# A change to a kernel

A Trainium2 kernel in raw Bass. Each change is traced through the code before it is run; then its result is given, and at the end why.

## The inputs

From the reference program:

~~~python
D_MODEL = 1024
BATCH = 1
SEQ = 1024
DEPTH = 1
A_HEADS = 4
A_HEAD_DIM = 64
A_WIDTH = A_HEADS * A_HEAD_DIM
A_DECAY_LORA = 64
A_ICL_LORA = 64
A_GATE_LORA = 128
A_LN_EPS = 64e-5
B_HEADS = 4
B_HEAD_DIM = 64
B_WIDTH = B_HEADS * B_HEAD_DIM
B_CONV = 4
B_CHUNK = 128
C_Q_HEADS = 8
C_KV_HEADS = 2
C_HEAD_DIM = 64
C_WIDTH = C_Q_HEADS * C_HEAD_DIM
C_KV_WIDTH = C_KV_HEADS * C_HEAD_DIM
WINDOW = 128
C_BLOCK = 128
N_BRANCH = 3
N_GROUPS = 4
EXPERTS_PER_GROUP = 8
N_EXPERTS = N_GROUPS * EXPERTS_PER_GROUP
TOP_K = 2
D_EXPERT = 512
MOE_BLOCK = 128
EPS = 1e-6
ADA_GATE_INIT = 0.5
A_SIZES = (A_WIDTH, A_WIDTH, A_WIDTH, A_DECAY_LORA, A_ICL_LORA, A_GATE_LORA)
A_SHIFT_WIDTH = sum(A_SIZES)
REST_SIZES = (B_WIDTH, B_WIDTH, B_WIDTH, B_WIDTH, B_HEADS, B_HEADS,
              C_WIDTH, C_KV_WIDTH, C_KV_WIDTH, N_BRANCH * D_MODEL)
N_IN = A_SHIFT_WIDTH + sum(REST_SIZES)
kernel_name = 'hybrid_rwkv7_mlstm_swa_hmoe_block'
~~~

The reference program's inputs, by name, type and shape:

~~~text
x: float32 [1, 1024, 1024]
c: float32 [1, 1024]
w_ada: float32 [1, 1024, 6144]
b_ada: float32 [1, 6144]
norm1_g: float32 [1, 1024]
norm2_g: float32 [1, 1024]
w_in: float32 [1, 1024, 5896]
mu_a: float32 [1, 1024]
w0_a: float32 [1, 256]
w2_a: float32 [1, 64, 256]
a0_a: float32 [1, 256]
a2_a: float32 [1, 64, 256]
g2_a: float32 [1, 128, 256]
kk_a: float32 [1, 256]
ka_a: float32 [1, 256]
rk_a: float32 [1, 4, 64]
lnx_g_a: float32 [1, 256]
lnx_b_a: float32 [1, 256]
conv_w_b: float32 [1, 4, 512]
conv_b_b: float32 [1, 512]
bi_b: float32 [1, 4]
bf_b: float32 [1, 4]
hn_g_b: float32 [1, 4, 64]
qn_g_c: float32 [1, 64]
kn_g_c: float32 [1, 64]
sink_c: float32 [1, 8]
w_br_a: float32 [1, 256, 1024]
w_br_b: float32 [1, 256, 1024]
w_br_c: float32 [1, 512, 1024]
w_out: float32 [1, 1024, 1024]
w_rg: float32 [1, 1024, 4]
b_rg: float32 [1, 4]
w_re: float32 [1, 1024, 32]
b_re: float32 [1, 32]
w_e_in: float32 [1, 32, 1024, 1024]
w_e_out: float32 [1, 32, 512, 1024]
~~~

## The kernel

This version passes the check below. Parts that the changes do not touch are left out, as marked.

~~~python
import concourse.bass as bass
from concourse import mybir
from contextlib import ExitStack
T, D = 1024, 1024
P = 128
NT, KT = T // P, D // P
# ... lines 7 to 15 stand in the diff
def hybrid_block(nc, I, out, dram):
    f32, i32 = mybir.dt.float32, mybir.dt.int32
    ALU, ACT, AX = mybir.AluOpType, mybir.ActivationFunctionType, mybir.AxisListType.X
    ds, ts = bass.ds, bass.ts
    x1_d, xn_d, yslot_d, gates_d, ga_d, mp_d = dram
    ctx = ExitStack()
    with ctx:
        SB = ctx.enter_context(nc.sbuf_tensor("arena", [P, 52992], f32))[:, :]
        PS = [ctx.enter_context(nc.psum_tensor(f"bank{i}", [P, 512], f32))[:, :] for i in range(8)]
        sems = {}
        def sem(name):
            if name not in sems:
                sems[name] = ctx.enter_context(nc.semaphore(name))
            return sems[name]
        def view(off, *dims):
            n = 1
            for d in dims:
                n *= d
            v = SB[:, off:off + n]
            if len(dims) == 2:
                v = v.rearrange("p (a b) -> p a b", a=dims[0])
            if len(dims) == 3:
                v = v.rearrange("p (a b c) -> p a b c", a=dims[0], b=dims[1])
            return v
# ... lines 40 to 49 left out
        RING = [view(0, 8, 512), view(4096, 8, 512)]
        HT = view(8192, KT, T)
        PA = view(16384, 8, T)
        ADA = [view(16384, 8, 512), view(20480, 8, 512)]
# ... lines 54 to 56 left out
        QC = view(32768, 4, T)
        KC = view(36864, 9 * P)
# ... lines 59 to 74 left out
        ident, ones = small(P), small(P)
# ... lines 76 to 177 left out
        k_rn = [view(31744, T), view(36864, T)]
        MT = [HT[:, c] for c in range(8)]
        GA = [view(TMP0 + T * c, T) for c in range(6)] + [view(26624, T), view(27648, T)]
        YT = [PA[:, 0], PA[:, 1], QK[:, 0], QK[:, 1], QC[:, 0], QC[:, 1], QC[:, 2], QC[:, 3]]
        WO = [view(22528, 8, 512), view(18432, 8, 512)]
        o_x = [view(28672 + 1024 * i, D) for i in range(2)]
        o_n = [view(30720 + 1024 * i, D) for i in range(2)]
        gt1, gtb = view(36864, D), view(37888, D)
        o_hT = view(TMP0 + 1024, KT, P)
        o_sq = view(TMP0 + 2048, D)
        r_lg = view(TMP0 + 3072, NT, 36)
        r0_ = [TMP0 + 3072 + 288]
        def rtmp(*dims):
            n = 1
            for d in dims:
                n *= d
            v = view(r0_[0], *dims)
            r0_[0] += n
            assert r0_[0] <= TMP1 + 2056
            return v
        r_8 = [rtmp(NT) for _ in range(10)]
        r_g4 = [rtmp(NT, NG) for _ in range(3)]
        r_m1, r_m2 = rtmp(NT, NE), rtmp(NT, NE)
        r_em, r_t = rtmp(NT, NE), rtmp(NT, NE)
        r_nx, r_cum, r_ov, r_io = (rtmp(NE) for _ in range(4))
# ... lines 203 to 225 stand in the diff
            return ap.unsqueeze(2).to_broadcast([ap.shape[0], ap.shape[1], n])
        def mm(o, l, r, start=True, stop=True):
            return nc.tensor.matmul(o, l, r, start=start, stop=stop)
        V, A, G, E = nc.vector, nc.scalar, nc.gpsimd, nc.tensor
        TT, TS, STT = V.tensor_tensor, V.tensor_scalar, V.scalar_tensor_tensor
        w_in = I["w_in"][0].rearrange("(k p) n -> p k n", p=P)
        w_ada = I["w_ada"][0].rearrange("(k p) n -> p k n", p=P)
        w_out = I["w_out"][0].rearrange("(k p) n -> p k n", p=P)
        w_bra = I["w_br_a"][0].rearrange("(k p) n -> p k n", p=P)
        w_brb = I["w_br_b"][0].rearrange("(k p) n -> p k n", p=P)
        w_brc = I["w_br_c"][0].rearrange("(a i q) n -> a q i n", a=2, q=N)
        x_t = I["x"][0].rearrange("(t p) n -> t p n", p=P)
        out_t = out[0].rearrange("(t p) n -> t p n", p=P)
        x1_t = x1_d.rearrange("(t p) n -> t p n", p=P)
        xn_t = xn_d.rearrange("(t p) n -> t p n", p=P)
        ys_b = yslot_d.rearrange("(b p) n -> b p n", p=P)
        OFF_QK, OFF_VO, OFF_IF, OFF_QC, OFF_KC, OFF_G = 1024, 1536, 2048, 2056, 2568, 2824
        def as_rows(ap):
            while len(ap.shape) > 1:
                ap = ap[0] if ap.shape[0] == 1 else ap.rearrange("a b -> (a b)")
            return ap.rearrange("(k p) -> k p", p=P)
        vec_rows, n = [], 0
        for name in ("b_ada", "norm1_g", "norm2_g", "mu_a", "w0_a", "a0_a", "kk_a", "ka_a", "rk_a", "conv_b_b", "conv_w_b", "c"):
            src = as_rows(I[name])
            vec_rows.append((vrow[n:n + src.shape[0], :], src))
            n += src.shape[0]
        for k, name in enumerate(("qn_g_c", "kn_g_c")):
            for a in range(2):
                vec_rows.append((vrow[n + k:n + k + 1, N * a:N * a + N], I[name]))
# ... lines 255 to 285 left out
        def _(sp):
# ... lines 287 to 289 left out
            def ada(i):
# ... lines 291 to 294 left out
                dst, loaded = (RING[i - 2], s_slot[i - 2]) if i in (2, 3) else (ADA[i % 2], sem(f"wide_in{i % 2}"))
                sp.dma_start(dst, w_ada[:, :, 512 * i:512 * i + 512]).then_inc(loaded, 16)
            def weights(r):
# ... lines 298 to 303 left out
                for dst, src in slot_loads(r):
                    sp.dma_start(dst, src).then_inc(s_slot[r % 2], 16)
# ... lines 306 to 320 left out
            def columns(dst, o, c):
                sp.dma_start(dst, w_in[:, :, ds(o + P * c, P)]).then_inc(sem("fill_w"), 16)
# ... lines 323 to 331 left out
            def first_gate(c):
                sp.wait_ge(sem("ga_out"), 2 * c)
                sp.dma_start(ga_d[ds(c - 1, 1)].rearrange("o p n -> (o p) n"), ga_o).then_inc(sem("part_st"), 16)
# ... lines 335 to 338 left out
            def weights_c(c):
                columns(FW, OFF_G + 2 * D, c)
                for a in range(2):
                    sp.dma_start(FWC[64 * a:64 * a + 64], w_brc[a, :, :, ds(P * c, P)]).then_inc(sem("fill_w"), 16)
            def weights_b(c):
                sp.dma_start(FWB, w_in[:, :, ds(OFF_G + D + P * c, P)]).then_inc(sem("fill_wb"), 16)
                sp.dma_start(FBB, w_brb[:, :, ds(P * c, P)]).then_inc(sem("fill_wb"), 16)
# ... lines 346 to 349 left out
            def part(c):
                sp.wait_ge(sem("m_added"), 2 * c)
                sp.dma_start(mp_d[ds(c - 1, 1)].rearrange("o p n -> (o p) n"), mp).then_inc(sem("part_st"), 16)
# ... lines 353 to 362 left out
            for c in range(KT):
# ... lines 364 to 368 left out
                sp.dma_start(WO[j], w_out[:, :, 512 * j:512 * j + 512]).then_inc(sem("merge_w"), 16)
            sp.wait_ge(sem("row_out"), 16 * 4)
# ... lines 371 to 378 stand in the diff
                    sp.wait_ge(sem("o_norm"), t - 1)
                    sp.wait_ge(sem("o_ss"), t - 1)
                sp.dma_start(o_x[t % 2], x_t[t]).then_inc(sem(f"rows_in{t % 2}"), 16)
            def expert_weights(e, s, first):
                if not first:
                    sp.wait_ge(sem("win_used"), e - 1)
                for j in range(2):
                    if first:
                        sp.wait_ge(sem("o_mm" if e else "m_pair"), 16)
                    sp.dma_start(WE[s][j], I["w_e_in"][0, ds(e, 1), 512 * j:512 * j + 512, :]
# ... lines 389 to 393 left out
                sp.dma_start(WE[s][2], I["w_e_out"][0, ds(e, 1)]
# ... lines 395 to 404 left out
            n_extra = sp.value_load(i_ex[0:1, NX:NX + 1], min_val=0, max_val=NX)
# ... lines 406 to 421 left out
        def _(pool):
            chain = [0]
            def link(ins):
                chain[0] += 1
                ins.then_inc(sem("pool_step"), 1)
                pool.wait_ge(sem("pool_step"), chain[0])
# ... lines 428 to 446 left out
            for q in range(7):
# ... lines 448 to 451 left out
                link(G.affine_select(out=v, in_=v, compare_op=ALU.is_ge, fill=0.0, base=0,
                                     pattern=[[-2 * n, m], [0, n]], channel_multiplier=1))
                link(G.affine_select(out=v, in_=v, compare_op=ALU.is_gt, fill=0.0, base=n,
# ... lines 455 to 457 left out
            link(G.affine_select(out=dist, in_=dist, compare_op=ALU.is_ge, fill=BIG, base=P,
                                 pattern=[[0, 2], [-1, 2 * P]], channel_multiplier=1))
            link(G.affine_select(out=dist, in_=dist, compare_op=ALU.is_gt, fill=BIG, base=0,
                                 pattern=[[0, 2], [1, 2 * P]], channel_multiplier=-1))
            link(G.memset(dist[:, 0, 0:P], BIG))
            link(G.memset(KC[:, 0:P], 0.0))
# ... lines 464 to 466 left out
            link(G.memset(RAW[1][:, 0:3], 0.0))
            link(G.iota(i_tok, pattern=[[P, NT]], base=0, channel_multiplier=1))
            G.memset(eps24, 1e-24).then_inc(sem("setup_pool"), 1)
            pool.wait_ge(sem("x_used"), NT)
            for b in range(NE, NB):
                pool.dma_start(ys_b[b].rearrange("p (a n) -> p a n", a=8), KC[:, 0:P].unsqueeze(1).to_broadcast([P, 8, P]))\
                    .then_inc(sem("slots_zero"), 16)
            pool.wait_ge(sem("c_normed"), 5)
            def attn(c, first=False):
                if not first:
                    pool.wait_ge(sem("c_scores"), c)
                G.tensor_copy(c_k, KC[:, ds(P * c, 2 * P)])
# ... lines 479 to 485 left out
            def mlstm(c, first=False):
# ... lines 487 to 490 left out
                G.tensor_copy(b_v[:, :, 0:64], VO[:, ds(c, 1), 0:256].rearrange("p o (h n) -> p (o h) n", h=H))\
                    .then_inc(sem("mix_staged"), 1)
                pool.wait_ge(sem("b_exp"), c + 1)
                G.tensor_tensor(b_e, b_e, U.unsqueeze(1).to_broadcast([P, H, P]), ALU.mult).then_inc(sem("b_masked"), 1)
# ... lines 495 to 497 left out
            pool.wait_ge(sem("slots_zero"), 16 * NX)
            pool.wait_ge(sem("a_prep"), 1)
            def tmix(c, first=False):
# ... lines 501 to 504 left out
                for q in range(7):
# ... lines 506 to 511 left out
                    G.tensor_tensor(a_lo[q % 2], a_sm[:, :, 0, :], lvl[:, q, :].unsqueeze(1).to_broadcast([P, H, P]),
# ... lines 513 to 519 left out
            for n in range(16):
                c, hs = n // 2, slice(512 * (n % 2), 512 * (n % 2) + 512)
# ... lines 522 to 528 left out
            G.iota(r_iP, pattern=[[1, P]], base=0, channel_multiplier=0, allow_small_or_imprecise_dtypes=True)\
# ... lines 530 to 533 left out
            def gather(e, s, wait):
                G.tensor_copy(i_ix[s], i_tab[:, ds(e, 1)]).then_inc(sem("ix_set"), 1)
                pool.wait_ge(sem("ix_set"), e + 1)
# ... lines 537 to 544 stand in the diff
            with pool.Fori(1, NE // 2) as i:
                for s in range(2):
                    pool.wait_ge(sem(f"xs{s}_in"), 16 * i)
                    gather(2 * i + s, s, True)
            n_extra = pool.value_load(i_ex[0:1, NX:NX + 1], min_val=0, max_val=NX)
            pool.wait_ge(sem("xs_used"), NE)
            with pool.If(n_extra > 0):
                with pool.Fori(0, NX) as j:
                    with pool.If(n_extra > j):
                        pool.wait_ge(sem("extra_go"), j + 1)
# ... lines 555 to 562 stand in the diff
            with pool.Else():
                pool.nop()
            pool.wait_ge(sem("slots_zero"), 16 * NX)
            pool.wait_ge(sem("extra_end"), 1)
            for t in range(NT):
                if t >= 4:
                    pool.wait_ge(sem("f_sum"), t - 3)
                for k, ix in enumerate((i_s1, i_s2)):
                    pool.indirect_dma_start(out=f_y[t % 4][k], out_offset=None, in_=yslot_d,
                                            in_offset=bass.IndirectOffsetOnAxis(ap=ix[:, t:t + 1], axis=0))\
                        .then_inc(fy_in[t % 4][0], 16)
        @block.tensor
        def _(pe):
            pe.wait_ge(sem("setup_pool"), CONSTS)
            pe.wait_ge(sem("vecs_in"), 16 * len(vec_rows))
            E.transpose(PS[7][:, 0:NV], vrow[0:NV, :], ident[0:NV, 0:NV]).then_inc(sem("vecs_T"), 1)
            def ada_row(i):
                pe.wait_ge(s_slot[0] if i else sem("wide_in0"), 16)
                for k in range(KT):
                    ins = mm(PS[7 - i][0:1, :], cond[:, k:k + 1], (RING[0] if i else ADA[0])[:, k, :], k == 0, k == KT - 1)
# ... lines 583 to 806 left out
            def tmix(c, first=False):
# ... lines 808 to 816 left out
                for h in range(H):
                    a, p = h % 2, h // 2
                    rows = slice(64 * a, 64 * a + 64)
                    ar = a_ar[rows, p].rearrange("p a n -> p (a n)")
                    mm(PS[2 + h][:, 0:256], a_bk[rows, p, 0, :], ar)
                    mm(PS[2 + h][:, 256:512], a_bk[rows, p, 1, :], ar).then_inc(sem("a_scores"), 1)
# ... lines 823 to 859 left out
                for h in range(H):
                    a, p = h % 2, h // 2
                    rows = slice(64 * a, 64 * a + 64)
                    mm(PS[3][rows, ts(p, P)], a_WU[:, h, 0:N], a_sm[:, h, 1, :])
                    ins = mm(PS[4][rows, ts(p, N)], a_WU[:, h, 0:N], a_tok[:, 0, ts(h, N)])
                for h in range(H):
                    a, p = h % 2, h // 2
                    rows = slice(64 * a, 64 * a + 64)
# ... lines 868 to 878 left out
                for h in range(H):
                    a, p = h % 2, h // 2
                    rows = slice(64 * a, 64 * a + 64)
# ... lines 882 to 905 left out
            def router(t):
                pe.wait_ge(sem("o_norm"), t + 1)
                for k in range(KT):
                    ins = E.transpose(PS[4 + k // 4][:, ts(k % 4, P)], o_n[t % 2][:, ts(k, P)], ident)
# ... lines 910 to 914 left out
                for k in range(KT):
                    ins = mm(PS[6][:, 0:36], o_hT[:, k, :], wr[:, k, :], k == 0, k == KT - 1)
                ins.then_inc(sem("r_mm"), 1)
            for t in range(NT):
                for j in range(2):
                    if t >= 2:
                        pe.wait_ge(sem("o_out"), 2 * (t - 2) + j + 1)
                    for k in range(KT):
                        ins = mm(PS[2 * (t % 2) + j], MT[k][:, ts(t, P)], WO[j][:, k, :], k == 0, k == KT - 1)
# ... lines 924 to 928 left out
            members = r_t.rearrange("p t e -> p (t e)")
# ... lines 930 to 933 left out
            for n in range(2 * NT):
                ins = mm(PS[7][:, 256:256 + NBP], r_hot[n % 2][:, n // 2, :], r_in[n % 2][:, n // 2, :], n == 0, n == 2 * NT - 1)
            ins.then_inc(sem("r_rank"), 1)
# ... lines 937 to 958 stand in the diff
                if lo:
                    pe.wait_ge(sem("e_act"), e)
# ... lines 961 to 964 left out
            def close(e, s, i):
                pe.wait_ge(sem("e_hT"), e + 1)
# ... lines 967 to 971 left out
            pe.wait_ge(sem("e_xT"), 1)
# ... lines 973 to 975 left out
            pe.wait_ge(sem("e_xT"), 2)
# ... lines 977 to 979 left out
            with pe.Fori(1, NE // 2) as i:
# ... lines 981 to 983 left out
                pe.wait_ge(sem("e_xT"), e + 1)
                xT(e + 1, 1)
                close(e - 1, 1, i - 1)
                pe.wait_ge(sem("y_out"), 2 * (e - 1))
                second(1)
                step(e + 1, 1, True, i)
                with pe.If(i < NE // 2 - 1):
                    pe.wait_ge(sem("xs0_in"), 16 * i + 32)
                    pe.wait_ge(sem("e_xT"), e + 2)
# ... lines 993 to 996 left out
                pe.wait_ge(sem("y_out"), 2 * e)
                second(0)
            pe.wait_ge(sem("e_act"), NE)
            hT()
            close(NE - 1, 1, NE // 2 - 1)
            pe.wait_ge(sem("y_out"), 2 * (NE - 1))
            second(1)
            n_extra = pe.value_load(i_ex[0:1, NX:NX + 1], min_val=0, max_val=NX)
            with pe.If(n_extra > 0):
                with pe.Fori(0, NX) as j:
                    with pe.If(n_extra > j):
                        pe.wait_ge(sem("extra_xs"), 16 * j + 16)
                        pe.wait_ge(sem("extra_w"), 48 * j + 48)
                        pe.wait_ge(sem("e_xT"), NE + j)
                        xT(0, 1)
                        pe.wait_ge(sem("e_xT"), NE + j + 1)
                        pe.wait_ge(sem("e_act"), NE + j)
                        first(1, 0)
                        first(1, 1).then_inc(sem("win_used"), 1)
                        pe.wait_ge(sem("e_act"), NE + j + 1)
                        hT()
                        pe.wait_ge(sem("e_hT"), NE + j + 1)
                        pe.wait_ge(sem("y_out"), 2 * (NE + j))
# ... lines 1020 to 1025 left out
        def _(act):
            chain = [0]
            def link(ins):
                chain[0] += 1
                ins.then_inc(sem("act_step"), 1)
                act.wait_ge(sem("act_step"), chain[0])
            for dst, src in vec_rows:
                act.dma_start(dst, src).then_inc(sem("vecs_in"), 16)
            for dst, src in smalls:
                act.dma_start(dst, src).then_inc(sem("small_in"), 16)
            act.wait_ge(sem("setup_dve"), VECS)
            A.activation(cond, cond, ACT.Silu).then_inc(sem("setup_act"), 1)
            act.wait_ge(sem("setup_pool"), CONSTS)
            def squares(t):
# ... lines 1040 to 1043 left out
                A.activation(ss[:, t:t + 1], ss[:, t:t + 1], ACT.Sqrt, scale=1.0 / D, bias=EPS).then_inc(sem("x_ss"), 1)
            for t in range(4):
                squares(t)
            for n in range(2):
                act.wait_ge(sem("ada_sum"), n + 1)
                A.activation(ada_r[n][0:1, :], PS[7 - 2 * n][0:1, :], ACT.Copy).then_inc(sem("setup_act"), 1)
# ... lines 1050 to 1072 left out
            def c_tile(dst, i):
# ... lines 1074 to 1078 left out
                for half in range(2):
                    act.wait_ge(sem("proj_out"), g[0] - 1 + half)
                    A.activation(c_sq[:, ts(half, 512)], dst[:, ts(half, 512)], ACT.Square).then_inc(sem("c_sq"), 1)
            def row(n):
# ... lines 1083 to 1085 left out
                A.activation(rowb[0:1, :], PS[7][0:1, :], ACT.Copy).then_inc(sem("row"), 1)
                act.wait_ge(sem("row"), n + 1)
                act.dma_start(gates_d[n // 2:n // 2 + 1, ts(n % 2, 512)], rowb[0:1, :]).then_inc(sem("row_out"), 16)
# ... lines 1089 to 1106 left out
            def silu_qk(i):
                act.wait_ge(sem("b_conv"), i + 1)
                A.activation(QK[:, i], QK[:, i], ACT.Silu).then_inc(sem("b_silu"), 1)
# ... lines 1110 to 1127 left out
            def attn(c):
# ... lines 1129 to 1134 left out
                A.activation(c_pT[:, 4:8, :], PS[3], ACT.Copy).then_inc(sem("c_pT_out_a"), 1)
                act.wait_ge(sem("mix_yT"), c + 1)
                A.activation(QC[:, :, ts(c, P)], PS[0].rearrange("p (i n) -> p i n", i=4), ACT.Copy).then_inc(sem("mix_done"), 1)
# ... lines 1138 to 1142 left out
            def mlstm(c, first=False):
# ... lines 1144 to 1146 left out
                A.activation(b_k, QK[:, 2:4, ts(c, P)], ACT.Copy, scale=N ** -0.5).then_inc(sem("b_k"), 1)
                act.wait_ge(sem("b_scores"), c + 1)
                A.activation(b_kt, PS[3][:, 0:256], ACT.Copy).then_inc(sem("b_kt"), 1)
# ... lines 1150 to 1154 left out
                A.activation(ga_o[:, 0:512], PS[5], ACT.Copy).then_inc(sem("ga_out"), 1)
                root(b_ms, c + 1)
                act.wait_ge(sem("fill"), F_B + 2 * c + 2)
                A.activation(ga_o[:, 512:1024], PS[6], ACT.Copy).then_inc(sem("ga_out"), 1)
# ... lines 1159 to 1190 left out
            def tmix(c, first=False):
# ... lines 1192 to 1198 left out
                A.activation(a_sg, PA[:, 7, ts(c, P)], ACT.Copy).then_inc(sem("a_sg"), 1)
# ... lines 1200 to 1202 left out
                A.activation(a_tok[:, 1:3, :], PS[1].rearrange("p (a n) -> p a n", a=2), ACT.Copy).then_inc(sem("a_tok"), 1)
                gate(c, 0, first)
                for q in range(1, 7):
                    act.wait_ge(sem("a_A1"), 7 * c + q + 1)
                    A.activation(a_A1, PS[2].rearrange("p (h n) -> p h n", h=H), ACT.Copy).then_inc(sem("a_A1s"), 1)
# ... lines 1208 to 1210 left out
                A.activation(a_AZ[:, :, N:P], PS[5][:, 0:256].rearrange("p (h n) -> p h n", h=H), ACT.Copy).then_inc(sem("a_Zs"), 1)
                gate(c, 2, first)
                act.wait_ge(sem("a_WU"), c + 1)
                A.activation(a_WU, PS[2].rearrange("p (h n) -> p h n", h=H), ACT.Copy).then_inc(sem("a_WUs"), 1)
# ... lines 1215 to 1217 left out
                A.activation(PA[:, 0:2, ts(c, P)], PS[0][:, 0:256].rearrange("p (a n) -> p a n", a=2), ACT.Copy)\
# ... lines 1219 to 1222 left out
            for c in range(KT):
                act.wait_ge(m_in[c % 4][0], m_in[c % 4][1] + 32 * (c // 4) + 32)
                A.activation(GA[c], GA[c], ACT.Sigmoid).then_inc(sem("m_sg"), 1)
            for t in range(NT):
                act.wait_ge(sem("o_x1"), t + 1)
# ... lines 1228 to 1231 left out
                A.activation(ss[:, t:t + 1], ss[:, t:t + 1], ACT.Sqrt, scale=1.0 / D, bias=EPS).then_inc(sem("o_ss"), 1)
# ... lines 1233 to 1235 left out
                for k in range(4):
                    ins = A.activation(o_hT[:, k, :], PS[4][:, ts(k, P)], ACT.Identity, scale=sc2[:, k:k + 1], bias=sh2[:, k:k + 1])
                ins.then_inc(sem("o_hT_a"), 1)
            for n, v in enumerate((r_g4[1].rearrange("p a b -> p (a b)"), r_8[5])):
                act.wait_ge(sem("r_arg"), n + 1)
                A.activation(v, v, ACT.Exp).then_inc(sem("r_exp"), 1)
            act.wait_ge(sem("router_dve"), SLOTS_KNOWN)
# ... lines 1243 to 1262 stand in the diff
            hT_out(0)
            silu(1)
            xT_out(2, 0)
# ... lines 1266 to 1277 left out
                    act.nop()
                store(e, 0)
# ... lines 1280 to 1286 stand in the diff
            with act.If(n_extra > 0):
                with act.Fori(0, NX) as j:
                    with act.If(n_extra > j):
                        xT_out(NE + j, 1)
# ... lines 1291 to 1298 stand in the diff
            with act.Else():
                act.nop()
# ... lines 1301 to 1303 left out
                act.dma_start(out_t[t], f_x[t]).then_inc(sem("rows_st0"), 16)
            act.wait_ge(sem("rows_st0"), 64 + 16 * NT)
        @block.vector
        def _(dve):
            chain = [0]
            dsem = sem("dve_step")
            def link(ins):
                chain[0] += 1
                ins.then_inc(dsem, 1)
                dve.wait_ge(dsem, chain[0])
# ... lines 1314 to 1329 left out
            def norm(t):
# ... lines 1331 to 1333 left out
                TS(XB[t % 4], XB[t % 4], r, None, ALU.mult).then_inc(sem("x_norm"), 1)
# ... lines 1335 to 1368 left out
            def c_norm(i):
                dst = QC[:, i] if i < 4 else KC[:, P:]
# ... lines 1371 to 1399 left out
            STT(g48(g_ax), gif[:, :, 4:8], -1.0, gif[:, :, 4:8], ALU.mult, ALU.max).then_inc(sem("gates_dve"), 1)
            dve.wait_ge(sem("gates_act"), G_LN)
            STT(g48(g_lf), gif[:, :, 4:8], 0.0, g48(g_t), ALU.min, ALU.subtract).then_inc(sem("gates_dve"), 1)
# ... lines 1403 to 1410 left out
            TS(g_D[0:32, :], ident[0:32, 0:32], g_cm[0:32, 127:128], None, ALU.mult).then_inc(sem("gates_dve"), 1)
# ... lines 1412 to 1424 left out
            TS(g_mr[0:32, :], g_cm[0:32, :], g_mc[0:32, 0:1], None, ALU.max).then_inc(sem("gates_dve"), 1)
# ... lines 1426 to 1430 left out
            def attn(c, row):
# ... lines 1432 to 1462 left out
                STT(pa, pa, mu[:, ds(c, 1)], RAW[0][:, 3:3 + T], ALU.mult, ALU.add).then_inc(sem("a_shift"), 1)
# ... lines 1464 to 1473 left out
            def mlstm(c):
                lk = body_link(11, c, begin=chain0)
                dve.wait_ge(sem("mix_staged"), NT + c + 1)
                TT(b_wv, b_v, bc(g_w[:, ts(c, 4)], 65), ALU.mult).then_inc(sem("b_wv"), 1)
# ... lines 1478 to 1494 left out
                for h in range(H):
                    a, p = h % 2, h // 2
                    rows = slice(64 * a, 64 * a + 64)
# ... lines 1498 to 1512 left out
                TT(b_hh, b_hh, VO[:, ds(c, 1), 256:512].rearrange("p o (h n) -> p (o h) n", h=H), ALU.mult).then_inc(sem("mix_y"), 1)
# ... lines 1514 to 1520 left out
            for p in range(2):
# ... lines 1522 to 1525 left out
                TS(KK[:, p], PA[:, 2 + p], kkc[:, p:p + 1], None, ALU.mult).then_inc(sem("a_kk"), 1)
                dve.wait_ge(sem("a_kk"), p + 1)
            dve.wait_ge(sem("slots_zero"), 16 * NX)
            tmp = RAW[0][:, 516:1028]
            for q in range(4):
# ... lines 1531 to 1534 left out
                TS(k_rn[p][:, hs], PS[4 + q], 1e-24, None, ALU.max).then_inc(sem("root_asked"), 1)
# ... lines 1536 to 1543 left out
            def gated(c, n, first=False):
# ... lines 1545 to 1550 left out
                dst = mp[:, ts(n, 512)] if n < 2 else m_t
                TT(dst, m_sg[n % 2], PS[7], ALU.mult).then_inc(sem("m_prod"), 1)
            def tmix(c, first=False):
# ... lines 1554 to 1558 left out
                TT(a_sgt, a_sgt, CS[:, :, ds(c + 1, 1), 64].rearrange("p a o -> p (a o)"), ALU.add).then_inc(sem("a_nb"), 1)
# ... lines 1560 to 1595 left out
                for h in range(H):
                    a, p = h % 2, h // 2
                    rows = slice(64 * a, 64 * a + 64)
# ... lines 1599 to 1605 left out
                lk(V.tensor_reduce(out=a_m4, in_=a_y, axis=AX, op=ALU.add))
                lk(TS(a_m4, a_m4, -1.0 / N, None, ALU.mult))
                lk(TT(a_y, a_y, bc(a_m4, N), ALU.add))
                lk(TT(a_y2, a_y, a_y, ALU.mult))
                lk(V.tensor_reduce(out=a_t4, in_=a_y2, axis=AX, op=ALU.add))
                root_by_act(TS(a_t4, a_t4, 1.0 / N, A_EPS, ALU.mult, ALU.add), ROOT_A + 1 + c)
                lk(V.reciprocal(a_t4, a_t4))
                lk(TT(a_y, a_y, bc(a_t4, N), ALU.mult))
# ... lines 1614 to 1618 left out
                lk(TT(a_y2, a_tok[:, 2, :].rearrange("p (h n) -> p h n", h=H), bc(a_bon, N), ALU.mult))
# ... lines 1620 to 1628 left out
            for n in range(16):
                dve.wait_ge(sem("m_pair"), n + 1)
                dve.wait_ge(sem("m_sg"), 4 * NT + n // 2 + 1)
                ga = GA[n // 2][:, ts(n % 2, 512)]
# ... lines 1633 to 1639 stand in the diff
                for k in range(4, 8):
                    ins = TS(o_hT[:, k, :], PS[5][:, ts(k - 4, P)], sc2[:, k:k + 1], sh2[:, k:k + 1], ALU.mult, ALU.add)
                ins.then_inc(sem("o_hT_v"), 1)
                dve.wait_ge(sem("r_mm"), t + 1)
                TT(r_lg[:, t, :], PS[6][:, 0:36], br, ALU.add).then_inc(sem("r_lg"), 1)
            for t in range(NT):
# ... lines 1646 to 1652 left out
                TT(o_x[t % 2], o_x[t % 2], o_n[t % 2], ALU.add).then_inc(sem("o_x1"), 1)
# ... lines 1654 to 1656 left out
                TS(o_n[t % 2], o_x[t % 2], r, None, ALU.mult).then_inc(sem("o_norm"), 1)
# ... lines 1658 to 1664 left out
            gmx, gsum, gi, l1, l2, te, w1, w2, s1, s2 = r_8
            gl = r_lg[:, :, 0:4]
            link(V.tensor_reduce(out=gmx, in_=gl, axis=AX, op=ALU.max))
            TT(r_g4[1], gl, bc(gmx, 4), ALU.subtract).then_inc(sem("r_arg"), 1)
            i4 = r_i4.unsqueeze(1).to_broadcast([P, NT, NG])
            i32_ = r_io.unsqueeze(1).to_broadcast([P, NT, NE])
            link(TT(r_g4[0], gl, bc(gmx, 4), ALU.is_lt))
            link(STT(r_g4[0], r_g4[0], 99.0, i4, ALU.mult, ALU.add))
            link(V.tensor_reduce(out=gi, in_=r_g4[0], axis=AX, op=ALU.min))
            link(TT(r_g4[2], i4, bc(gi, 4), ALU.not_equal))
            em4 = r_em.rearrange("p t (g e) -> p t g e", g=NG)
            for g in range(NG):
                ins = STT(em4[:, :, g, :], bc(r_g4[2][:, :, g], 8), -BIG, r_lg[:, :, 4 + 8 * g:12 + 8 * g], ALU.mult, ALU.add)
            link(ins)
            def best(l, m):
                link(V.tensor_reduce(out=l, in_=r_em, axis=AX, op=ALU.max))
                link(TT(r_t, r_em, bc(l, NE), ALU.is_lt))
                link(STT(r_t, r_t, 99.0, i32_, ALU.mult, ALU.add))
                link(V.tensor_reduce(out=te, in_=r_t, axis=AX, op=ALU.min))
                link(TT(m, i32_, bc(te, NE), ALU.is_equal))
            best(l1, r_m1)
            link(STT(r_em, r_m1, -2 * BIG, r_em, ALU.mult, ALU.add))
            best(l2, r_m2)
            TT(r_t, r_m1, r_m2, ALU.add).then_inc(sem("router_dve"), 1)
# ... lines 1689 to 1691 left out
            link(V.tensor_reduce(out=gsum, in_=r_g4[1], axis=AX, op=ALU.add))
            link(TS(w2, te, 1.0, None, ALU.add))
            link(TT(gsum, gsum, w2, ALU.mult))
            link(V.reciprocal(w1, gsum))
            link(TT(w2, w1, te, ALU.mult))
            dve.wait_ge(sem("r_rank"), 1)
            for t in range(NT):
# ... lines 1699 to 1727 stand in the diff
                ins = TS(r_ex[:, j, :], r_cum, float(j), None, ALU.is_le)
            link(ins)
            link(V.tensor_reduce(out=r_exs[:, 0:NX], in_=r_ex, axis=AX, op=ALU.add))
            link(TS(r_exs[:, 0:NX], r_exs[:, 0:NX], float(NE - 1), None, ALU.min))
            link(V.tensor_copy(r_exs[:, NX:NX + 1], r_cum[:, NE - 1:NE]))
            link(V.tensor_copy(i_ex, r_exs))
            dve.wait_ge(sem("r_rank"), 2)
# ... lines 1735 to 1760 stand in the diff
                    with dve.If(n_extra > j):
                        dve.wait_ge(sem("extra_go"), j + 1)
                        activate(NE + j)
                        y_out(NE + j, 0, None)
# ... lines 1765 to 1769 left out
            for t in range(NT):
                y0, y1 = f_y[t % 4]
                dve.wait_ge(fy_in[t % 4][0], fy_in[t % 4][1] + 32 * (t // 4) + 32)
                link(STT(f_x[t], y0, w1[:, t:t + 1], f_x[t], ALU.mult, ALU.add))
                STT(f_x[t], y1, w2[:, t:t + 1], f_x[t], ALU.mult, ALU.add).then_inc(sem("f_sum"), 1)
def kernel(**inputs):
# ... lines 1776 to 1779 left out
    arrays, I = {}, {}
    for name, a in inputs.items():
        a = np.ascontiguousarray(a)
        arrays[f"in_{name}"] = a
        I[name] = nc.dram_tensor(f"in_{name}", a.shape, mybir.dt.from_np(a.dtype), kind="ExternalInput").ap()
    f32, i32 = mybir.dt.float32, mybir.dt.int32
    out = nc.dram_tensor("out_0", (1, T, D), f32, kind="ExternalOutput").ap()
    dram = [nc.dram_tensor(n, s, d, kind="Internal").ap() for n, s, d in (
        ("x1", (T, D), f32), ("xnorm", (T, D), f32), ("y_slots", (NB * P, D), f32),
        ("gate_rows", (2, D), f32),
        ("first_gate", (KT, P, T), f32), ("merged_part", (KT, P, T), f32))]
    hybrid_block(nc, I, out, dram)
    r = run_bass_kernel_spmd(nc, [arrays], core_ids=[0])
    return r.results[0]["out_0"]
~~~

## The check

Each version is built for the chip and then run in the instruction-level simulator with its race detector on. The run must end, and the outputs must be finite and agree with the reference within bounds. A version can fail by a data race, a semaphore race, a deadlock, NaN or inf, wrong values, a read of memory that it has not written, or a refusal by the build. The simulator fills memory that was never written with NaN and refuses most reads of bytes that still belong to an earlier tile.

## Change 1, to the kernel above

~~~diff
--- before.py
+++ after.py
@@ -7,9 +7,11 @@
 H, N = 4, 64
 CH = 8
 NG, NE, TOPK, DE = 4, 32, 2, 512
-NX = (T * TOPK - 1) // P
+CAP = 96
+NX = (T * TOPK - 1) // CAP
 NB = NE + NX
-NBP = 48
+NBP = 56
+QT = 32
 EPS, A_EPS = 1e-6, 64e-5
 KAPPA = 0.6065306597126334
 BIG = 1e30
@@ -203,23 +205,23 @@
         r_i4 = rtmp(NG)
         r_ex = rtmp(NX, NE)
         r_iP, r_tok = rtmp(P), rtmp(NT)
-        r_pos, r_blk = [rtmp(NT), rtmp(NT)], [rtmp(NT), rtmp(NT)]
+        r_p, r_div = [rtmp(2, NT) for _ in range(3)], rtmp(2, NT)
         r_hot = [view(26624, NT, P), view(27648, NT, P)]
-        r_in = [rtmp(NT, NBP), rtmp(NT, NBP)]
+        r_in = [view(28672, NT, NBP), view(29184, NT, NBP)]
         r_pre, r_rk = rtmp(NT + 1, NE), rtmp(NT, NE)
         r_exs = rtmp(NX + 1)
         sb_i = ctx.enter_context(nc.sbuf_tensor("ints", [P, 160], i32))[:, :]
         i_tok, i_s1, i_s2 = (sb_i[:, 8 * k:8 * k + 8] for k in range(3))
         i_tab = sb_i[:, 40:40 + NBP]
-        i_ex = sb_i[:, 88:88 + NX + 1]
-        i_hi, i_lo = sb_i[:, 104:112], sb_i[:, 112:120]
+        i_ex = sb_i[:, 100:100 + NX + 1]
         i_ix = [sb_i[:, 152:153], sb_i[:, 153:154], sb_i[:, 154:155]]
         WE = [[view(12288 * s + 4096 * j, 4, 1024) for j in range(3)] for s in range(2)]
         e_xs = [view(24576, D), view(25600, D)]
-        e_xT = [view(26624, KT, P), view(27648, KT, P)]
-        e_h, e_hT, e_g = view(32768, DE), view(33280, 4, P), view(33792, DE)
-        e_y = [view(34304, D), view(35328, D)]
-        gt2, gt2b = view(38912, D), e_y[1]
+        e_xT = [view(26624, KT, CAP), view(27648, KT, CAP)]
+        e_h, e_hT, e_g = view(32768, 3, P), view(33280, 4, CAP), view(33792, 3, P)
+        e_y = [view(34304, 768), view(35328, 768)]
+        E_GU = [PS[3], PS[4], PS[7]]
+        gt2, gt2b = view(38912, 768), e_y[1]
         f_x = [view(1024 * t, D) for t in range(NT)]
         f_y = [[view(12288 + 2048 * i, D), view(12288 + 2048 * i + 1024, D)] for i in range(4)]
         def bc(ap, n):
@@ -371,8 +373,10 @@
             sp.dma_start(gt1, gates_d[0:1, :].to_broadcast([P, D])).then_inc(sem("gate_in"), 16)
             sp.dma_start(gtb, I["b_ada"][:, 2 * D:3 * D].to_broadcast([P, D])).then_inc(sem("gate_in"), 16)
             sp.wait_ge(sem("m_added"), 2 * NT + 2)
-            sp.dma_start(gt2, gates_d[1:2, :].to_broadcast([P, D])).then_inc(sem("gt2_in"), 16)
-            sp.dma_start(gt2b, I["b_ada"][:, 5 * D:6 * D].to_broadcast([P, D])).then_inc(sem("gt2_in"), 16)
+            for dst, src in ((gt2, gates_d[1:2, :]), (gt2b, I["b_ada"][:, 5 * D:6 * D])):
+                sp.dma_start(dst[0:CAP, :], src[:, 0:768].to_broadcast([CAP, 768])).then_inc(sem("gt2_in"), 16)
+                for t in range(3):
+                    sp.dma_start(dst[CAP:P, ts(t, 256)], src[:, 768:D].to_broadcast([QT, 256])).then_inc(sem("gt2_in"), 16)
             for t in range(NT):
                 if t >= 2:
                     sp.wait_ge(sem(f"rows_st{t % 2}"), 16 * (t // 2))
@@ -537,8 +541,8 @@
                 if wait:
                     pool.wait_ge(sem("xs_used"), e - 1)
                 pool.sem_inc(sem("gather_go"), 1)
-                pool.indirect_dma_start(out=e_xs[s], out_offset=None, in_=xn_d,
-                                        in_offset=bass.IndirectOffsetOnAxis(ap=i_ix[s], axis=0))\
+                pool.indirect_dma_start(out=e_xs[s][0:CAP], out_offset=None, in_=xn_d,
+                                        in_offset=bass.IndirectOffsetOnAxis(ap=i_ix[s][0:CAP], axis=0))\
                     .then_inc(sem(f"xs{s}_in"), 16)
             gather(0, 0, False)
             gather(1, 1, False)
@@ -555,8 +559,8 @@
                         G.tensor_copy(i_ix[2], i_tab[:, ds(NE + j, 1)]).then_inc(sem("ix_set"), 1)
                         pool.wait_ge(sem("ix_set"), NE + 1 + j)
                         pool.sem_inc(sem("gather_go"), 1)
-                        pool.indirect_dma_start(out=e_xs[1], out_offset=None, in_=xn_d,
-                                                in_offset=bass.IndirectOffsetOnAxis(ap=i_ix[2], axis=0))\
+                        pool.indirect_dma_start(out=e_xs[1][0:CAP], out_offset=None, in_=xn_d,
+                                                in_offset=bass.IndirectOffsetOnAxis(ap=i_ix[2][0:CAP], axis=0))\
                             .then_inc(sem("extra_xs"), 16)
                     with pool.Else():
                         pool.nop()
@@ -937,22 +941,33 @@
             pe.wait_ge(sem("router_dve"), SLOTS_KNOWN)
             def xT(e, s):
                 for k in range(KT):
-                    ins = E.transpose(PS[k // 4][:, ts(k % 4, P)], e_xs[s][:, ts(k, P)], ident)
+                    ins = E.transpose(PS[k // 4][:, ts(k % 4, CAP)], e_xs[s][0:CAP, ts(k, P)], ident[0:CAP, 0:CAP])
                 ins.then_inc(sem("xs_used"), 1)
             def first(s, j):
-                for u in range(2):
-                    for k in range(4):
-                        ins = mm(PS[3 + u], e_xT[s][:, 4 * j + k, :], WE[s][j][:, k, ts(u, DE)], j == 0 and k == 0, j == 1 and k == 3)
+                for k in range(4):
+                    w = WE[s][j][:, k, :].rearrange("p (h q n) -> p h q n", h=2, q=4)
+                    for r in range(3):
+                        for c in range(4):
+                            t, q = (c, r) if c < 3 else (r, 3)
+                            ins = mm(E_GU[r][32 * c:32 * c + 32, 0:256].rearrange("p (h n) -> p h n", h=2),
+                                     e_xT[s][:, 4 * j + k, ts(t, QT)], w[:, :, q, :],
+                                     j == 0 and k == 0, j == 1 and k == 3)
                 return ins
             def hT():
-                for k in range(4):
-                    ins = E.transpose(PS[2][:, ts(k, P)], e_h[:, ts(k, P)], ident)
+                for q in range(3):
+                    E.transpose(PS[2][:, ts(q, CAP)], e_h[0:CAP, q, :], ident[0:CAP, 0:CAP])
+                for t in range(3):
+                    ins = E.transpose(PS[2][:, ds(3 * CAP + QT * t, QT)], e_h[CAP:P, t, :], ident[CAP:P, CAP:P])
                 ins.then_inc(sem("hT"), 1)
             def second(s):
-                for u in range(2):
+                for r in range(3):
                     for k in range(4):
-                        ins = mm(PS[5 + u], e_hT[:, k, :], WE[s][2][:, k, ts(u, 512)], k == 0, k == 3)
-                    ins.then_inc(sem("y"), 1)
+                        for c in range(4):
+                            t, q = (c, r) if c < 3 else (r, 3)
+                            ins = mm(PS[5 + r // 2][32 * c:32 * c + 32, ts(r % 2, 256)], e_hT[:, k, ts(t, QT)],
+                                     WE[s][2][:, k, ts(q, 256)], k == 0, k == 3)
+                    if r:
+                        ins.then_inc(sem("y"), 1)
             def step(e, s, lo, i):
                 pe.wait_ge(sem(f"win{s}_in"), 32 * i + 32)
                 pe.wait_ge(sem("e_xT"), e + 1)
@@ -1243,20 +1258,27 @@
             def xT_out(e, s):
                 act.wait_ge(sem("xs_used"), e + 1)
                 for k in range(KT):
-                    ins = A.activation(e_xT[s][:, k, :], PS[k // 4][:, ts(k % 4, P)], ACT.Identity,
+                    ins = A.activation(e_xT[s][:, k, :], PS[k // 4][:, ts(k % 4, CAP)], ACT.Identity,
                                        scale=sc2[:, k:k + 1], bias=sh2[:, k:k + 1])
                 ins.then_inc(sem("e_xT"), 1)
             def hT_out(e):
                 act.wait_ge(sem("hT"), e + 1)
-                A.activation(e_hT, PS[2].rearrange("p (k n) -> p k n", k=4), ACT.Copy).then_inc(sem("e_hT"), 1)
+                A.activation(e_hT, PS[2][:, 0:4 * CAP].rearrange("p (k n) -> p k n", k=4), ACT.Copy).then_inc(sem("e_hT"), 1)
             def silu(e, first=False):
                 act.wait_ge(sem("win_used"), e + 1)
                 if not first:
                     act.wait_ge(sem("e_act"), e)
-                A.activation(e_g, PS[3], ACT.Silu).then_inc(sem("e_silu"), 1)
+                for r in range(3):
+                    ins = A.activation(e_g[:, r, :], E_GU[r][:, 0:P], ACT.Silu)
+                ins.then_inc(sem("e_silu"), 1)
+            def store_rows(b, y, stored):
+                rows = ys_b[ds(b, 1)].rearrange("o p n -> (o p) n")
+                act.dma_start(rows[0:CAP, 0:768], y[0:CAP, :]).then_inc(stored, 16)
+                act.dma_start(rows[0:CAP, 768:D].rearrange("(t p) n -> p t n", p=QT),
+                              y[CAP:P, :].rearrange("p (t n) -> p t n", t=3)).then_inc(stored, 16)
             def store(e, s):
                 act.wait_ge(sem("y_out"), 2 * e + 2)
-                act.dma_start(ys_b[ds(e, 1)].rearrange("o p n -> (o p) n"), e_y[s]).then_inc(sem(f"y_st{s}"), 16)
+                store_rows(e, e_y[s], sem(f"y_st{s}"))
             xT_out(0, 0)
             silu(0, True)
             xT_out(1, 1)
@@ -1280,7 +1302,7 @@
             hT_out(NE - 1)
             store(NE - 1, 1)
             for s in range(2):
-                act.wait_ge(sem(f"y_st{s}"), 16 * NE // 2)
+                act.wait_ge(sem(f"y_st{s}"), 32 * NE // 2)
             n_extra = act.value_load(i_ex[0:1, NX:NX + 1], min_val=0, max_val=NX)
             act.wait_ge(sem("slots_zero"), 16 * NX)
             act.sem_inc(sem("extra_go"), 1)
@@ -1291,8 +1313,8 @@
                         silu(NE + j)
                         hT_out(NE + j)
                         act.wait_ge(sem("y_out"), 2 * (NE + j) + 2)
-                        act.dma_start(ys_b[ds(NE + j, 1)].rearrange("o p n -> (o p) n"), e_y[0]).then_inc(sem("y_stx"), 16)
-                        act.wait_ge(sem("y_stx"), 16 * j + 16)
+                        store_rows(NE + j, e_y[0], sem("y_stx"))
+                        act.wait_ge(sem("y_stx"), 32 * j + 32)
                         act.sem_inc(sem("extra_go"), 1)
                     with act.Else():
                         act.nop()
@@ -1633,7 +1655,7 @@
                 TT(ga, ga, PS[n % 4], ALU.mult).then_inc(sem("m_prod"), 1)
             dve.wait_ge(sem("gate_in"), 32)
             link(TT(gt1, gt1, gtb, ALU.add))
-            dve.wait_ge(sem("gt2_in"), 32)
+            dve.wait_ge(sem("gt2_in"), 128)
             TT(gt2, gt2, gt2b, ALU.add)
             def router(t):
                 dve.wait_ge(sem("o_T"), t + 1)
@@ -1699,29 +1721,32 @@
                 link(TT(r_pre[:, t + 1], r_pre[:, t], PS[6][:, ds(64 + NE * t, NE)], ALU.add))
             TT(r_rk, r_pre[:, 0:NT], PS[7][:, 0:256].rearrange("p (t e) -> p t e", t=NT), ALU.add)
             r_cnt = r_pre[:, NT]
-            link(TS(r_nx, r_cnt, float(P), None, ALU.is_gt))
-            for m in range(2, NT):
-                link(STT(r_nx, r_cnt, float(P * m), r_nx, ALU.is_gt, ALU.add))
+            link(TS(r_nx, r_cnt, float(CAP), None, ALU.is_gt))
+            for m in range(2, (T - 1) // CAP + 1):
+                link(STT(r_nx, r_cnt, float(CAP * m), r_nx, ALU.is_gt, ALU.add))
             link(V.tensor_tensor_scan(out=r_cum, data0=ones[:, 0:NE], data1=r_nx, initial=0.0, op0=ALU.mult, op1=ALU.add))
             link(TT(r_ov, r_cum, r_nx, ALU.subtract))
             link(TT(r_ov, r_ov, r_io, ALU.subtract))
-            link(TS(r_ov, r_ov, float(NE - 1), float(P), ALU.add, ALU.mult))
-            link(TS(r_em, r_rk, float(P), None, ALU.is_ge))
-            link(TT(r_em, r_em, r_ov.unsqueeze(1).to_broadcast([P, NT, NE]), ALU.mult))
-            link(TT(r_em, r_em, r_rk, ALU.add))
-            link(STT(r_em, i32_, float(P), r_em, ALU.mult, ALU.add))
+            link(TS(r_ov, r_ov, float(NE - 1), None, ALU.add))
             dve.wait_ge(sem("setup_pool"), R_IOTAP)
             link(V.tensor_copy(r_tok, i_tok))
-            for a, (m, sl, isl) in enumerate(((r_m1, s1, i_s1), (r_m2, s2, i_s2))):
-                link(TT(r_t, m, r_em, ALU.mult))
-                link(V.tensor_reduce(out=sl, in_=r_t, axis=AX, op=ALU.add))
-                link(V.tensor_copy(isl, sl))
-                TS(i_hi, isl, 7, None, ALU.logical_shift_right)
-                link(TS(i_lo, isl, P - 1, None, ALU.bitwise_and))
-                V.tensor_copy(r_blk[a], i_hi)
-                link(V.tensor_copy(r_pos[a], i_lo))
-                TT(r_hot[a], r_iP.unsqueeze(1).to_broadcast([P, NT, P]), bc(r_pos[a], P), ALU.is_equal)
-                link(TT(r_in[a], r_iP[:, 0:NBP].unsqueeze(1).to_broadcast([P, NT, NBP]), bc(r_blk[a], NBP), ALU.is_equal))
+            for a, m in enumerate((r_m1, r_m2)):
+                for n, v in enumerate((r_rk, i32_, r_ov.unsqueeze(1).to_broadcast([P, NT, NE]))):
+                    link(TT(r_t, m, v, ALU.mult))
+                    link(V.tensor_reduce(out=r_p[n][:, a, :], in_=r_t, axis=AX, op=ALU.add))
+            rank, own, over = r_p
+            link(TS(r_div, rank, float(CAP), None, ALU.is_ge))
+            link(TT(over, over, r_div, ALU.mult))
+            for m in range(2, (T - 1) // CAP + 1):
+                link(STT(r_div, rank, float(CAP * m), r_div, ALU.is_ge, ALU.add))
+            link(TT(own, own, over, ALU.add))
+            link(TT(own, own, r_div, ALU.add))
+            link(STT(rank, r_div, -float(CAP), rank, ALU.mult, ALU.add))
+            link(STT(r_div, own, float(P), rank, ALU.mult, ALU.add))
+            for a, isl in enumerate((i_s1, i_s2)):
+                V.tensor_copy(isl, r_div[:, a, :])
+                TT(r_hot[a], r_iP.unsqueeze(1).to_broadcast([P, NT, P]), bc(rank[:, a, :], P), ALU.is_equal)
+                link(TT(r_in[a], r_iP[:, 0:NBP].unsqueeze(1).to_broadcast([P, NT, NBP]), bc(own[:, a, :], NBP), ALU.is_equal))
                 ins = TT(r_in[a], r_in[a], bc(r_tok, NBP), ALU.mult)
             ins.then_inc(sem("router_dve"), 1)
             for j in range(NX):
@@ -1735,26 +1760,29 @@
             V.tensor_copy(i_tab, PS[7][:, 256:256 + NBP]).then_inc(sem("router_dve"), 1)
             def activate(e):
                 dve.wait_ge(sem("e_silu"), e + 1)
-                TT(e_h, e_g, PS[4], ALU.mult).then_inc(sem("e_act"), 1)
+                for r in range(3):
+                    ins = TT(e_h[:, r, :], e_g[:, r, :], E_GU[r][:, P:2 * P], ALU.mult)
+                ins.then_inc(sem("e_act"), 1)
             def y_out(e, s, wait):
                 for u in range(2):
                     dve.wait_ge(sem("y"), 2 * e + u + 1)
                     if u == 0 and wait is not None:
                         dve.wait_ge(sem(f"y_st{s}"), wait)
-                    TT(e_y[s][:, ts(u, 512)], PS[5 + u], gt2[:, ts(u, 512)], ALU.mult).then_inc(sem("y_out"), 1)
+                    cols = slice(512 * u, 512 * u + (512, 256)[u])
+                    TT(e_y[s][:, cols], PS[5 + u][:, 0:(512, 256)[u]], gt2[:, cols], ALU.mult).then_inc(sem("y_out"), 1)
             activate(0)
             activate(1)
             y_out(0, 0, None)
             activate(2)
             y_out(1, 1, None)
             activate(3)
-            y_out(2, 0, 16)
+            y_out(2, 0, 32)
             with dve.Fori(2, NE // 2) as i:
                 activate(2 * i)
-                y_out(2 * i - 1, 1, 16 * (i - 1))
+                y_out(2 * i - 1, 1, 32 * (i - 1))
                 activate(2 * i + 1)
-                y_out(2 * i, 0, 16 * i)
-            y_out(NE - 1, 1, 16 * (NE // 2 - 1))
+                y_out(2 * i, 0, 32 * i)
+            y_out(NE - 1, 1, 32 * (NE // 2 - 1))
             n_extra = dve.value_load(i_ex[0:1, NX:NX + 1], min_val=0, max_val=NX)
             with dve.If(n_extra > 0):
                 with dve.Fori(0, NX) as j:
~~~

### Trace

1. Diff in order.
 - Constants: CAP=96, NX=2047//96=21, NB=53, NBP=56, QT=32.
 - Views: `r_p`, `r_div` are new, `r_in` moves to 28672 and 29184, `i_ex` moves to 100:122, and the expert tiles shrink.
 - SP: eight gate loads on `gt2_in`.
 - Pool: gathers into 96 partitions.
 - PE: column tiles in PS[3], PS[4], PS[7], and new layouts in PS[0..2], PS[5], PS[6].
 - ACT: three Silu pieces, and two stores per block on `y_st*` and `y_stx`.
 - DVE: slot arithmetic, three products, y_out widths, waits scaled by 32.

2. Space. `i_tab` is 40:96, `i_ex` is 100:122 and `i_ix` starts at 152, so they are disjoint. For rtmp, `r_ex` grows 480→672, `r_p`/`r_div` take 64 where 32 stood, and `r_exs` grows 16→22. The two `r_in` tiles (768) leave. The net is a shrink, so the assert holds. Each `r_in` is 8*56=448 words, ending at 29120 and 29632. `e_h` ends at 33152, `e_hT` at 33664 and `e_g` at 34176. `e_y` ends at 35072 and 36096.

3. Gate layout. Rows 0:96 get gate columns 0:768. Rows 96:128 get columns 768:1024 three times. There are two tensors with four DMAs each, 8*16=128, which is what `wait_ge(sem("gt2_in"), 128)` asks. The whole [128,768] is written before the TT reads it.

4. Extra blocks. `range(2, 11)` covers m up to 10. A count of 1024 exceeds 96*10, giving 10 extras and 11 blocks of 96 = 1056 rows. The sum of floor((cnt-1)/96) stays at or below 21=NX. Count 96 gives 0 and count 97 gives 1.

5. Slot arithmetic. Take expert 5, exclusive cum 2, rank 200.
 - `over` = 2-5+31 = 28, and `r_div` at m=1 is 1, so over stays 28.
 - Then m=2 makes r_div 2, and own = 5+28+2 = 35 = 32+2+(2-1), the right block. Rank = 200-192 = 8, slot 35*128+8.
 - With rank 50, over is multiplied by 0, own=5, slot 5*128+50.
 - The multiply of `over` precedes the m=2 accumulation, as needed. Each dependent step goes through `link`.
 - Rank 1023 gives div 10 and remainder 63.

6. Table. `PS[7][:, 256:312]` lies inside the bank. `r_hot` is 128 wide and `r_in` 56 wide. Vacant slots give token 0, a legal gather row. Rows 96:128 of a block stay unwritten in DRAM, but remainders are at most 95, so `i_s1` and `i_s2` never name them. `r_t` is rewritten only after `r_rank` 1. `i_s1` is followed on DVE by a linked TT and by the final increment.

7. `xT`. Input [96,128] with a 96x96 identity gives [128,96] at 96*(k%4), ending at column 384. `xT_out` reads the same ranges. Partitions of `e_xs` above 95 are not read.

8. `first`. For r=1: c=0,1,2 take tokens 32c and quarter 1, while c=3 takes tokens 32..63 and quarter 3. Output starts 0/32/64/96 are the legal column tiles for M=32. The moving view [128,2,128] gives 256 columns, gate then up. Does a later start clear another group's bits? The PSUM page of the Trainium skill bounds clearing by bank × quadrant, and each quadrant of each bank has one group, opened at j=0,k=0. Accumulation over eight terms is intact.

9. PS[7] is newly used in the expert loop. Its last reader is the copy to `i_tab`. The first gather copies `i_tab`, and its data feeds xT(0), xT_out(0) and then `first`. That dependence orders the copy before the overwrite. Later reuse follows `e_act`, whose increment now sits on the third TT reading PS[7].

10. `activate` and `silu`. ACT reads 0:128 of each bank, and DVE reads 128:256 after `e_silu`. ACT's next Silu waits `e_act`. No simultaneous bank access appears. `e_h[0:96,q]` is quarter q, and `e_h[96:128,t]` is quarter 3 of tokens 32t.

11. `hT`. Quarters 0..2 land at 0:288, and quarter 3 at 288+32t up to 384. Both operands of the last three start at partition 96, K=32. Could the K=96 and K=32 transposes collide in PS[2] as different row tiles? The measured collision concerns row tiles of one tiling mode. Here the last three share one row tile, and the earlier ones span 96 rows. The skill does not settle whether those overlap in time; a residual risk stands, though MATMULs complete in program order.

12. `second`. r=0 fills PS[5] 0:256, r=1 fills PS[5] 256:512 and r=2 fills PS[6] 0:256. The start at r=1 clears bits after r=0's sum is complete, and the data stays. `if r:` gives two `y` increments, at PS[5] full and PS[6] full. DVE's 512 and 256 columns match, and 768 is filled. Writing PS[6] while DVE reads PS[5] uses separate banks.

13. Stores. Row 96+p, piece t goes to DRAM row 32t+p, columns 768:1024; both sides are [32,3,256]. Each block adds 32.
 - First: `y_out(2, 0, 32)` waits for block 0.
 - Loop i=2: e=3 waits 32 (block 1), and e=4 waits 64 (blocks 0, 2).
 - Last: e=31 waits 32*15=480.
 - ACT's final wait is 512 = 16 blocks*32.
 - Extras: `y_stx` waits 32j+32 before `extra_go`.
 Every wait equals all increments issued so far, so partial completions cannot satisfy it.

14. `r_in` over `o_x[0]` (28672..29695). The last tenants are tile t=6's compute and its store to x1. Compute readers precede `o_norm` and router work. The store is less clear: SP's printed waits on `rows_st0` reach 16*3=48 before reloading t=6, and ACT's final wait counts 64 plus 128. The fourth increment, that of t=6, is not seen waited by DVE in printed lines before it writes `r_in[0]`. The store's issue and most of DVE's lines 1646 to 1664 are left out. In time, the whole of t=7, its router and dozens of linked ops lie between. The suspicion is neither closed nor proved.

15. Zeroing and final gather. 21 zero DMAs give 336=16*NX, and every wait uses NX. DRAM `y_slots` has 53*128 rows, with the highest block 52.

16. Weighing. Arithmetic, layouts and counts agree throughout. The riskiest new access is `r_in[0]` over the `o_x[0]` store, with ordering in unprinted lines; the row-tile switch in PS[2] comes second. The new PS[7] use is closed by `V.tensor_copy(i_tab, ...)` feeding the gather. A pass is forecast, and a data race is the likeliest failure.

Verdict before the run: it passes the check (chance of passing: 63 in 100).

### Result

The version failed with a data race.

~~~text
RaceCondition: Single-core race (core 0)
WRITE(arena) without proper synchronization with prior op READ(arena) that updates rows_st0 to 64, but this WRITE only waited on rows_st0 >= 48. The prior op is SDMA packets on HWDGE queue of Activation (qActDynamicHW) engines 0,1,2,3,4,5,6,7,8,9,10,11,12,13,14,15 (#45 on engine 0).
Prior Instruction I-4169 : ACT DMACopy wait:S[o_x1]>=7 out=[dt.float32@x1_set+786432:[[1024, 128], [1, 1024]]] in=[dt.float32@arena_set+28672:[[52992, 128], [1, 1024]]] queue=qActDynamicHW mode=Copy oob_is_err=True cce_op=AluOpType.bypass single_packet=False ant_dge_precooked=True  update:S[rows_st0]+=16
Current Instruction I-5882 : DVE TensorTensor out=[dt.float32@arena_set+28672:[[52992, 128], [1, 448]]] in=[dt.float32@arena_set+44660:[[52992, 128], [0, 8], [1, 56]], dt.float32@arena_set+44812:[[52992, 128], [1, 8], [0, 56]]] op=AluOpType.is_equal  update:S[dve_step]++1
~~~

## Trying a fix

Step 14 found it: I-5882 writes `r_in[0]` at 28672 knowing `rows_st0` >= 48, while I-4169, ACT's store of `o_x[0]`, brings it to 64. DVE must wait for 64 before either write; `r_in[1]` at 29184 overlaps the same tile.

~~~diff
--- before.py
+++ after.py
@@ -1730,4 +1730,5 @@
             link(TS(r_ov, r_ov, float(NE - 1), None, ALU.add))
             dve.wait_ge(sem("setup_pool"), R_IOTAP)
+            dve.wait_ge(sem("rows_st0"), 64)
             link(V.tensor_copy(r_tok, i_tok))
             for a, m in enumerate((r_m1, r_m2)):
~~~

Four even-numbered stores of 16 make 64, so the wait covers every read of `o_x[0]` before both `r_in` tiles are written. The final output stores also raise `rows_st0`, but likely only after `f_sum`, which DVE raises after this wait; no cycle appears. The main risk is a later fault hidden by this race, in the column tiles, the two-part stores or the K=32 transposes in `PS[2]`. Their counts and layouts agree, so a pass is favoured. Chance of passing: 83 in 100.

The patched version passed the check.

The run confirms that the added wait for 64 cures the simulated fault; the patched version was not run on a chip. The change stays whole. The try says that the wait "covers every read of `o_x[0]`". It counts the four stores' reads, while compute readers rest on other waits. That the later increments follow `f_sum` is a guess at left-out lines. The printed lines do place them after this wait: `silu(1)` on ACT waits for `e_act`, which DVE raises later than the wait, and ACT issues the output stores after `silu(1)`. The wait could stand directly before the first `r_in` write, or `r_in` could move off `o_x`.

## Why change 1 failed

The deciding rule is the DMA page's in the Trainium skill: completion is known only from the full semaphore count. Before the change `r_in` came from `rtmp`, outside `o_x`, so its writes needed no wait for the last store. After it, DVE's writes rest on 48 of the 64, so a chip is unprotected too in the failing version and could store wrong x1 rows (not run).

The trace in hindsight. Step 14 found the exact pair, then left it open: "In time, the whole of t=7, its router and dozens of linked ops lie between". Elapsed work is not an order on a DMA that reads SBUF. The computed values DVE receives prove that compute readers finished, not that the store did. A passing kernel that, in the printed lines, did not write `o_x[0]` again after tile 6 had no need of a DVE wait for that store, so its pass was no evidence of one. Step 16 then ranked this as a mere risk and forecast a pass. Step 6 is too broad on one point that did not decide the run: Pool zeroes all 128 rows of the extra blocks, so rows 96:128 stay unwritten only in blocks 0 to 31.

Step 11 left open the row-tile switch in `PS[2]`: three K=96 transposes, then three K=32 ones from partition 96, all writing every quadrant of that bank. The patched version has it too. Completion in program order does not remove it, and the PSUM page warns of different row tiles in one bank, measured within one tiling mode. The simulator pass does not settle it.

To carry over. When scratch moves onto a buffer whose last user is a DMA, count its semaphore to the value that this DMA's completion brings it to, and find a wait for that value on a path to the new writer. Here the wait that served the last reload stops one store short.
